# Forget-gate cumulative sums broadcast across partitions as split float32r matmuls in place of one fp32 matmul

A Trainium2 kernel in raw Bass, reviewed for correctness before it was run.

## The reference

~~~python
import jax, jax.numpy as jnp
from jax import lax
import numpy as np
D_MODEL = 1024
BATCH = 1
SEQ = 256
DEPTH = 2
CHUNK = 64
N_A_LAYERS = DEPTH // 2
N_B_LAYERS = DEPTH - N_A_LAYERS
HEAD_DIM = 64
N_HEADS_A = D_MODEL // HEAD_DIM
N_HEADS_B = D_MODEL // HEAD_DIM
N_KV_HEADS_B = 4
GROUP_B = N_HEADS_B // N_KV_HEADS_B
WINDOW = 128
WINDOW_CHUNKS = WINDOW // CHUNK
Q_BLOCK = 128
D_FF = 2816
RMS_EPS = 1e-6
MACARON_WEIGHT = 0.5
N_NORMS = 6
kernel_name = "yoco_fox_swa_sink_macaron"
def rmsnorm(x, g):
    xf = x.astype(jnp.float32)
    y = xf * lax.rsqrt(jnp.mean(xf * xf, axis=-1, keepdims=True) + RMS_EPS)
    return (y * g.astype(jnp.float32)).astype(x.dtype)
def swiglu(h, w_gate, w_up, w_down):
    return (jax.nn.silu(h @ w_gate) * (h @ w_up)) @ w_down
def alibi_slopes(n):
    return 2.0 ** (-8.0 * jnp.arange(1, n + 1, dtype=jnp.float32) / n)
def fox_attention(q, k, v, log_f):
    b, s, h, d = q.shape
    nb = s // Q_BLOCK
    c = jnp.cumsum(log_f, axis=1).transpose(0, 2, 1)
    qb = q.reshape(b, nb, Q_BLOCK, h, d).transpose(1, 0, 2, 3, 4)
    cb = c.reshape(b, h, nb, Q_BLOCK).transpose(2, 0, 1, 3)
    kpos = jnp.arange(s)
    scale = HEAD_DIM ** -0.5
    def block(args):
        qi, ci, i = args
        logits = jnp.einsum('bqhd,bkhd->bhqk', qi, k).astype(jnp.float32) * scale
        logits = logits + ci[..., :, None] - c[:, :, None, :]
        qpos = i * Q_BLOCK + jnp.arange(Q_BLOCK)
        causal = kpos[None, :] <= qpos[:, None]
        logits = jnp.where(causal, logits, -jnp.inf)
        p = jax.nn.softmax(logits, axis=-1).astype(v.dtype)
        return jnp.einsum('bhqk,bkhd->bqhd', p, v)
    out = lax.map(block, (qb, cb, jnp.arange(nb)))
    return out.transpose(1, 0, 2, 3, 4).reshape(b, s, h * d)
def fox_mixer(h, w_in, b_f, w_o):
    b, s, _ = h.shape
    hd = N_HEADS_A * HEAD_DIM
    proj = h @ w_in
    q = proj[..., :hd].reshape(b, s, N_HEADS_A, HEAD_DIM)
    k = proj[..., hd:2 * hd].reshape(b, s, N_HEADS_A, HEAD_DIM)
    v = proj[..., 2 * hd:3 * hd].reshape(b, s, N_HEADS_A, HEAD_DIM)
    log_f = jax.nn.log_sigmoid(proj[..., 3 * hd:].astype(jnp.float32) + b_f.astype(jnp.float32))
    return fox_attention(q, k, v, log_f) @ w_o
def swa_sink_attention(q, k, v, sinks):
    b, s = q.shape[0], q.shape[1]
    nc = s // CHUNK
    w = WINDOW_CHUNKS
    def band(t):
        tc = t.reshape(b, nc, CHUNK, N_KV_HEADS_B, HEAD_DIM)
        tp = jnp.pad(tc, ((0, 0), (w - 1, 0), (0, 0), (0, 0), (0, 0)))
        return jnp.concatenate([tp[:, i:i + nc] for i in range(w)], axis=2)
    kb, vb = band(k), band(v)
    qc = q.reshape(b, nc, CHUNK, N_KV_HEADS_B, GROUP_B, HEAD_DIM)
    logits = jnp.einsum('bnqkgd,bnskd->bnkgqs', qc, kb).astype(jnp.float32) * (HEAD_DIM ** -0.5)
    qi = jnp.arange(CHUNK)
    kj = jnp.arange(w * CHUNK)
    dist = jnp.abs((w - 1) * CHUNK + qi[:, None] - kj[None, :]).astype(jnp.float32)
    slopes = alibi_slopes(N_HEADS_B).reshape(N_KV_HEADS_B, GROUP_B)
    logits = logits - slopes[:, :, None, None] * dist
    key_chunk = jnp.arange(nc)[:, None] - (w - 1) + kj[None, :] // CHUNK
    valid = key_chunk >= 0
    logits = jnp.where(valid[None, :, None, None, None, :], logits, -jnp.inf)
    sink = sinks.astype(jnp.float32).reshape(N_KV_HEADS_B, GROUP_B)[None, None, :, :, None]
    m = jnp.maximum(logits.max(axis=-1), sink)
    e = jnp.exp(logits - m[..., None])
    p = e / (e.sum(axis=-1) + jnp.exp(sink - m))[..., None]
    out = jnp.einsum('bnkgqs,bnskd->bnqkgd', p.astype(vb.dtype), vb)
    return out.reshape(b, s, N_HEADS_B * HEAD_DIM)
def setup_inputs(seed: int = 0) -> dict:
    key = jax.random.key(seed)
    ks = jax.random.split(key, 16)
    D, F = D_MODEL, D_FF
    hd_a = N_HEADS_A * HEAD_DIM
    hd_b = N_HEADS_B * HEAD_DIM
    kv_b = N_KV_HEADS_B * HEAD_DIM
    nrm = lambda k, shape, fan_in: jax.random.normal(k, shape, jnp.float32) * fan_in ** -0.5
    return {
        "x": jax.random.normal(ks[0], (BATCH, SEQ, D), jnp.float32),
        "ffn_w_gate": nrm(ks[1], (DEPTH, 2, D, F), D),
        "ffn_w_up": nrm(ks[2], (DEPTH, 2, D, F), D),
        "ffn_w_down": nrm(ks[3], (DEPTH, 2, F, D), F),
        "norm_g": 1.0 + 0.05 * jax.random.normal(ks[4], (DEPTH, N_NORMS, D), jnp.float32),
        "a_w_in": nrm(ks[5], (N_A_LAYERS, D, 3 * hd_a + N_HEADS_A), D),
        "a_b_f": jax.random.uniform(ks[6], (N_A_LAYERS, N_HEADS_A), jnp.float32, 1.0, 6.0),
        "a_w_o": nrm(ks[7], (N_A_LAYERS, hd_a, D), hd_a),
        "kv_norm_g": 1.0 + 0.05 * jax.random.normal(ks[8], (D,), jnp.float32),
        "b_w_kv": nrm(ks[9], (D, 2 * kv_b), D),
        "b_w_q": nrm(ks[10], (N_B_LAYERS, D, hd_b), D),
        "b_sinks": 0.5 * jax.random.normal(ks[11], (N_B_LAYERS, N_HEADS_B), jnp.float32),
        "b_w_o": nrm(ks[12], (N_B_LAYERS, hd_b, D), hd_b),
    }
def reference(x, ffn_w_gate, ffn_w_up, ffn_w_down, norm_g, a_w_in, a_b_f, a_w_o,
              kv_norm_g, b_w_kv, b_w_q, b_sinks, b_w_o):
    b, s, _ = x.shape
    kv_b = N_KV_HEADS_B * HEAD_DIM
    def macaron_half(x, l, j):
        h = rmsnorm(x, norm_g[l, 4 * j])
        y = swiglu(h, ffn_w_gate[l, j], ffn_w_up[l, j], ffn_w_down[l, j])
        return x + MACARON_WEIGHT * rmsnorm(y, norm_g[l, 4 * j + 1])
    k_shared = None
    v_shared = None
    for l in range(DEPTH):
        x = macaron_half(x, l, 0)
        h = rmsnorm(x, norm_g[l, 2])
        if l < N_A_LAYERS:
            y = fox_mixer(h, a_w_in[l], a_b_f[l], a_w_o[l])
        else:
            j = l - N_A_LAYERS
            q = (h @ b_w_q[j]).reshape(b, s, N_HEADS_B, HEAD_DIM)
            y = swa_sink_attention(q, k_shared, v_shared, b_sinks[j]) @ b_w_o[j]
        x = x + rmsnorm(y, norm_g[l, 3])
        x = macaron_half(x, l, 1)
        if l == N_A_LAYERS - 1:
            kv = rmsnorm(x, kv_norm_g) @ b_w_kv
            k_shared = kv[..., :kv_b].reshape(b, s, N_KV_HEADS_B, HEAD_DIM)
            v_shared = kv[..., kv_b:].reshape(b, s, N_KV_HEADS_B, HEAD_DIM)
    return x
_drawn_inputs = setup_inputs
def setup_inputs(seed=0):
    import zlib
    import numpy as np
    out = dict(_drawn_inputs(seed))
    spreads = {}
    factors = {}
    for name, (base, spread) in spreads.items():
        noise = np.random.default_rng([zlib.crc32(name.encode()), seed]).standard_normal(out[name].shape)
        drawn = base * np.exp(spread * noise) if base else spread * noise
        out[name] = __import__('jax').numpy.asarray(drawn.astype(out[name].dtype))
    for name, factor in factors.items():
        out[name] = (out[name] * factor).astype(out[name].dtype)
    return out
~~~

## The kernel before

This version passed the check below.

Parts that the change does not touch are left out, as marked.

~~~python
from contextlib import ExitStack
import numpy as np
import concourse.bass as bass
from concourse import mybir
F32 = mybir.dt.float32
F32R = mybir.dt.float32r
ALU = mybir.AluOpType
ACT = mybir.ActivationFunctionType
AX = mybir.AxisListType
P = 128
NB = 2
D = 1024
DC = D // P
F = 2816
FC = 256
STEPS = F // FC
DH = 64
H = D // DH
PAIRS = H // 2
KVH = 4
COLS = 512
RING = 3
DMAS = 2
EPS = 1e-6
SEG = 3 * P
MASKED = -1.0e38
FAR = 1.0e38
GAINS = 3
GU = (0, 1)
HT = 2
Y = 4
SC = (0, 1)
PTB = (2, 3)
OT = 4
CB = 6
V0_BANKS = (2, 3)
FIRST_ROWS = (5, 6)
Q1_BANKS = (7, 6)
ROWS = (5, 7)
def constants():
    k, s = np.arange(P)[:, None], np.arange(P)[None, :]
    ident = np.eye(P)
    tri = k <= s
    diag = np.where(s <= k, 0.0, MASKED)
# ... lines 45 to 49 left out
    dist = np.concatenate([band(q0, keys[:, :P]), band(q1, keys)], 1)
    return np.concatenate([ident, tri, np.ones((P, P)), causal, dist], 1).astype(np.float32)
def trunk(nc, x_in, w_gate, w_up, w_down, norm_g, a_w_in, a_b_f, a_w_o, kv_norm_g, b_w_kv, b_w_q,
          b_sinks, b_w_o, tables, out):
    ctx = ExitStack()
    with ctx:
        def sb(name, shape, dt=F32):
            return ctx.enter_context(nc.sbuf_tensor(name, shape, dt))
        def sem(name):
            return ctx.enter_context(nc.semaphore(name))
# ... lines 60 to 69 left out
        ht_lo = sb("ht_lo", [P, 2, NB * P], F32R)
        ht_last_hi = sb("ht_last_hi", [P, 2, NB * P], F32R)
        ht_last_lo = sb("ht_last_lo", [P, 2, NB * P], F32R)
        zeros = sb("zeros", [P, COLS], F32R)
        rows = sb("rows", [P, NB, COLS])
        silu = rows[:, 0, :].rearrange("p (t f) -> p t f", t=NB)
        hid = rows[:, 1, :].rearrange("p (t f) -> p t f", t=NB)
        v_rows = sb("v_rows", [P, NB, D])
        q_t = sb("q_t", [P, PAIRS, NB * P])
        k_t = sb("k_t", [P, PAIRS, NB * P])
        probs = sb("probs", [P, 3, 2, SEG])
        probs_t = sb("probs_t", [P, 2, 2, SEG])
        decay = sb("decay", [P, 2, SEG])
        table = sb("table", [P, 3 * P + 2 * SEG])
        ident, tri, ones = table[:, 0:P], table[:, P:2 * P], table[:, 2 * P:3 * P]
        tri_ones = table[:, P:3 * P]
        causal, dist = table[:, 3 * P:3 * P + SEG], table[:, 3 * P + SEG:]
        wf_raw = sb("wf_raw", [P, DC, H])
        wf_hi = sb("wf_hi", [P, DC, P], F32R)
        wf_lo = sb("wf_lo", [P, DC, P], F32R)
        f_rows = sb("f_rows", [H, NB * P])
        fz = sb("fz", [P, 4, NB, H])
        logf = sb("logf", [P, NB, H])
        c_tok = sb("c_tok", [P, NB, H])
        c_t = sb("c_t", [H, NB * P])
        bf = sb("bf", [P, H])
        sinks = sb("sinks", [P, H])
        half_power = sb("half_power", [P, 1])
        unread = sb("unread", [P, 8])
        ss_y = sb("ss_y", [P, NB, 2])
        ss_x = sb("ss_x", [P, NB])
        r_y = sb("r_y", [P, NB])
        r_x = sb("r_x", [P, NB])
        r_tmp = sb("r_tmp", [P, 2, NB])
        mx = sb("mx", [P, 2, 2, NB])
        neg_mx = sb("neg_mx", [P, 2, 2, NB])
        sums = sb("sums", [P, 2, 2, NB])
        sink_d = sb("sink_d", [P, 2, 2, NB])
        sink_e = sb("sink_e", [P, 2, 2, NB])
        recip = sb("recip", [P, 2, 2, NB])
        ps = ctx.enter_context(nc.psum_tensor("ps", [P, 8, 512], F32))
        raw_landed = [sem(f"raw_landed{i}") for i in range(RING)]
        hi_ready, lo_ready, unit_used = sem("hi_ready"), sem("lo_ready"), sem("unit_used")
        hi_half_ready, lo_half_ready = sem("hi_half_ready"), sem("lo_half_ready")
        x_landed = [sem(f"x_landed{t}") for t in range(NB)]
        gain_landed = [sem(f"gain_landed{i}") for i in range(GAINS)]
        ident_landed, table_landed, small_landed = sem("ident_landed"), sem("table_landed"), sem("small_landed")
        out_done = sem("out_done")
        zeros_ready, wf_hi_ready, wf_ready = sem("zeros_ready"), sem("wf_hi_ready"), sem("wf_ready")
        pool_step, dve_step, act_step = sem("pool_step"), sem("dve_step"), sem("act_step")
        sq_y_ready, r_y_ready, sq_x_ready, r_x_ready = (sem("sq_y_ready"), sem("r_y_ready"), sem("sq_x_ready"),
                                                        sem("r_x_ready"))
        x_ready, xg_ready, xt_raw = sem("x_ready"), sem("xg_ready"), sem("xt_raw")
        xt_hi_ready, xt_ready = sem("xt_hi_ready"), sem("xt_ready")
        gu0_ready, silu_ready, hid_ready, ht_raw = (sem("gu0_ready"), sem("silu_ready"), sem("hid_ready"),
                                                    sem("ht_raw"))
        ht_hi_ready, ht_ready, y0_ready = sem("ht_hi_ready"), sem("ht_ready"), sem("y0_ready")
        f_raw, f_rows_ready, f_t_raw, fz_ready, fe_ready = (sem("f_raw"), sem("f_rows_ready"), sem("f_t_raw"),
                                                            sem("fz_ready"), sem("fe_ready"))
        logf_ready, c_raw, c_ready = sem("logf_ready"), sem("c_raw"), sem("c_ready")
        rows_act, rows_dve, rows_t = sem("rows_act"), sem("rows_dve"), sem("rows_t")
        heads_act, heads_dve = sem("heads_act"), sem("heads_dve")
        cb_raw, decay_ready, sc_raw, logits_done = (sem("cb_raw"), sem("decay_ready"), sem("sc_raw"),
                                                    sem("logits_done"))
        neg_mx_ready, exp_ready, probs_ready = sem("neg_mx_ready"), sem("exp_ready"), sem("probs_ready")
        pt_raw, pt_ready, ot_raw, ot_hi_ready, ot_ready = (sem("pt_raw"), sem("pt_ready"), sem("ot_raw"),
                                                           sem("ot_hi_ready"), sem("ot_ready"))
        N_FFN, N_FOX, N_KV, N_SWA = 3 * STEPS, 16, 2, 8
        U_FFN0 = 0
        U_FOX = U_FFN0 + N_FFN
        U_FFN1 = U_FOX + N_FOX
        U_KV = U_FFN1 + N_FFN
        U_FFN2 = U_KV + N_KV
        U_SWA = U_FFN2 + N_FFN
        U_FFN3 = U_SWA + N_SWA
        U_FFN = [U_FFN0, U_FFN1, U_FFN2, U_FFN3]
        QK = [0, 4, 6, 10]
        V = [2, 8]
        F_OUT, S_OUT = 12, 4
        ROW_ORDER = ["qk0", "v0", "qk1", "qk2", "v1", "qk3", "kv", "q0", "q1"]
        TURN_ORDER = ["qk0", "qk1", "qk2", "qk3", "kv", "q0", "q1"]
        FFN_PREP = [0, 2, 4, 6]
        P_FOX, P_KV, P_SWA = 1, 3, 5
        VERSION = [0, 1, 2, 3, 3, 4, 5]
        GAIN_ROWS = [(0, 0), (0, 1), (0, 2), (0, 3), (0, 4), (0, 5), None, (1, 0), (1, 1), (1, 2), (1, 3), (1, 4),
                     (1, 5)]
        PRE = [0, 2, 4, 6, 7, 9, 11]
        POST = [1, 3, 5, 8, 10, 12]
        BOUNDARY = {1: 0, 2: 1, 3: 2, 5: 3, 6: 4}
        SUBLAYERS = len(POST)
        WEIGHT = [4.0, 1.0, 4.0, 4.0, 1.0, 4.0]
        QS = 2 * NB
# ... lines 162 to 172 left out
        def _(sp):
            def load_gain(m):
# ... lines 175 to 179 left out
                row = GAIN_ROWS[m]
                src = kv_norm_g if row is None else norm_g[row[0], row[1]]
                sp.dma_start(gains[:, m % GAINS, :], src.partition_broadcast(P)).then_inc(gain_landed[m % GAINS], 16)
            def load(u, pieces, i=0):
# ... lines 184 to 283 left out
        def _(act):
# ... lines 285 to 290 left out
            def split(u, i=0):
                act.wait_ge(raw_landed[u % RING], DMAS * 16 * (u // RING + 1) + DMAS * 16 * i)
                if u >= RING or looped(i):
                    act.wait_ge(unit_used, u - RING + 1 + 3 * i)
                nc.scalar.activation(w_hi[:, u % RING], w_raw[:, u % RING], ACT.Copy).then_inc(hi_ready, 1)
            def split_in_halves(u):
                act.wait_ge(raw_landed[u], DMAS * 16)
                nc.scalar.activation(w_hi[:, u, 0:2], w_raw[:, u, 0:2], ACT.Copy).then_inc(hi_half_ready, 1)
                nc.scalar.activation(w_hi[:, u, 2:4], w_raw[:, u, 2:4], ACT.Copy).then_inc(hi_ready, 1)
            squared = []
            def square(src, dst, ready, value, scale=1.0):
# ... lines 302 to 316 left out
            def xt_part(k, t, half):
                n = 2 * t + half
                act.wait_ge(xt_raw, QS * k + n + 1)
                nc.scalar.activation(xt_hi[:, k % 2, 4 * half:4 * half + 4, t * P:(t + 1) * P],
                                     ps[:, n, :].rearrange("p (c t) -> p c t", t=P),
                                     ACT.Copy).then_inc(xt_hi_ready, 1)
            def boundary(b, last_unit, k):
                act.wait_ge(y0_ready, b + 1)
                square_y(b, 0, 0)
                square_y(b, 0, 1)
                if k is not None:
                    split(last_unit + 2)
                    xt_part(k, 0, 0)
                act.wait_ge(unit_used, last_unit + 1)
                square_y(b, 1, 0)
                if k is not None:
                    xt_part(k, 0, 1)
                square_y(b, 1, 1)
                if k is not None:
                    split(last_unit + 3)
                    xt_part(k, 1, 0)
# ... lines 338 to 351 left out
            def ht_part(n, i=0, dst=ht_hi):
                act.wait_ge(ht_raw, n + 1 + i)
                nc.scalar.activation(dst[:, :, :], ps[:, HT, :].rearrange("p (c t) -> p c t", c=2),
                                     ACT.Copy).then_inc(ht_hi_ready, 1)
            def ffn(f):
                u, n = U_FFN[f], STEPS * f
                silu_step(f, u + 1, n, first=True)
                split(u + 3)
                ht_part(n)
# ... lines 361 to 372 left out
            def rows_out(last_unit, dst, bank=ROWS[0]):
                act.wait_ge(unit_used, last_unit + 1)
                act.wait_ge(r_x_ready, NB * VERSION[P_FOX if last_unit < U_FFN1 else P_SWA] + NB)
                nc.scalar.activation(dst, ps[:, bank, :], ACT.Copy, scale=r_x[:, 0:1]).then_inc(rows_act, 1)
            def heads_out(name, dst, scale):
                act.wait_ge(rows_t, made(TURN_ORDER, name))
                nc.scalar.activation(dst, ps[:, turn_banks(name)[0], :].rearrange("p (c t) -> p c t", c=2), ACT.Copy,
                                     scale=scale).then_inc(heads_act, 1)
            def exps(pair):
# ... lines 382 to 390 left out
            def probs_t_out(pair):
# ... lines 392 to 394 left out
                for j in range(2):
                    last = nc.scalar.activation(probs_t[:, pair % 2, j, :], ps[:, PTB[j], 0:SEG], ACT.Copy)
                last.then_inc(pt_ready, 1)
            def ot_part(pair):
                act.wait_ge(ot_raw, pair + 1)
                nc.scalar.activation(xt_hi[:, 0, pair % PAIRS, :], ps[:, ot_bank(pair), 0:NB * P], ACT.Copy)\
                  .then_inc(ot_hi_ready, 1)
            def qk_rows_out(g):
                rows_out(U_FOX + QK[g] + 1, rows[:, 0, :], bank=(ROWS if g else FIRST_ROWS)[0])
            def q_out(g):
                heads_out(f"qk{g}", q_t[:, 2 * g:2 * g + 2, :], DH ** -0.5)
            act.wait_ge(pool_step, 1)
            load_table(ACT.Silu)
            xt_part(0, 0, 0)
            xt_part(0, 0, 1)
            split_in_halves(0)
            xt_part(0, 1, 0)
            xt_part(0, 1, 1)
            split_in_halves(1)
            square_x(0)
            split(2)
            act.dma_start(table[:, P:], tables[:, P:]).then_inc(table_landed, 16)
            act.dma_start(wf_raw[:, :, :], a_w_in[0, :, 3 * D:3 * D + H].rearrange("(k p) h -> p k h", p=P))\
               .then_inc(small_landed, 16)
            act.dma_start(bf[:, :], a_b_f[0].partition_broadcast(P)).then_inc(small_landed, 16)
            act.dma_start(sinks[:, :], b_sinks[0].partition_broadcast(P)).then_inc(small_landed, 16)
            ffn(0)
            U = U_FOX
            act.wait_ge(small_landed, 48)
            act.wait_ge(zeros_ready, 3)
            nc.scalar.activation(wf_hi[:, :, 0:H], wf_raw[:, :, :], ACT.Copy).then_inc(wf_hi_ready, 1)
            boundary(0, U - 1, P_FOX)
            qk_rows_out(0)
            split(U + 3)
            act.wait_ge(f_raw, 1)
            nc.scalar.activation(f_rows[:, :], ps[0:H, 0, 0:NB * P], ACT.Copy).then_inc(f_rows_ready, 1)
            q_out(0)
            split(U + 4)
            act.wait_ge(fz_ready, 1)
            nc.scalar.activation(fz[:, 2], fz[:, 1], ACT.Exp).then_inc(act_step, 1)
            act.wait_ge(act_step, 1)
            nc.scalar.activation(fz[:, 3], fz[:, 2], ACT.Ln, bias=1.0).then_inc(fe_ready, 1)
            split(U + 5)
            act.wait_ge(c_raw, 1)
            nc.scalar.activation(c_t[:, :], ps[0:H, 1, 0:NB * P], ACT.Copy)
            nc.scalar.activation(c_tok[:, :, :], ps[:, 1, NB * P:NB * P + NB * H].rearrange("p (t h) -> p t h", h=H),
                                 ACT.Copy).then_inc(c_ready, 1)
            load_table(ACT.Exp)
            rows_out(U + V[0] + 1, v_rows[:, 0, 0:COLS], bank=V0_BANKS[0])
            split(U + 6)
            exps(0)
            probs_t_out(0)
            split(U + 7)
            exps(1)
            qk_rows_out(1)
            ot_part(0)
            q_out(1)
            probs_t_out(1)
            split(U + 8)
            exps(2)
            ot_part(1)
            probs_t_out(2)
            split(U + 9)
            exps(3)
            qk_rows_out(2)
            ot_part(2)
            q_out(2)
            probs_t_out(3)
            split(U + 10)
# ... lines 464 to 494 left out
            for twin in range(2):
                nc.scalar.activation(rows[:, 0, :].rearrange("p (h s d) -> p h s d", s=2, d=DH)[:, :, twin, :],
                                     ps[:, FIRST_ROWS[0], 0:KVH * DH].rearrange("p (h d) -> p h d", d=DH), ACT.Copy,
                                     scale=r_x[:, 0:1])
            nc.scalar.activation(v_rows[:, 0, 0:KVH * DH], ps[:, FIRST_ROWS[0], KVH * DH:COLS], ACT.Copy,
                                 scale=r_x[:, 0:1]).then_inc(rows_act, 1)
            xt_part(4, 1, 0)
# ... lines 502 to 505 left out
            U = U_SWA
# ... lines 507 to 534 left out
            boundary(5, U_FFN3 + N_FFN - 1, None)
        @block.vector
        def _(dve):
            steps = [0]
# ... lines 539 to 542 left out
            def split(u, i=0):
                dve.wait_ge(hi_ready, u + 1 + 3 * i)
                nc.vector.tensor_tensor(w_lo[:, u % RING], w_raw[:, u % RING], w_hi[:, u % RING].bitcast(F32),
                                        ALU.subtract).then_inc(lo_ready, 1)
            def split_half(u, n):
                part = (slice(None), u % RING, slice(2 * n, 2 * n + 2))
                if n == 0 and u < 2:
                    dve.wait_ge(hi_half_ready, u + 1)
                else:
                    dve.wait_ge(hi_ready, u + 1)
                nc.vector.tensor_tensor(w_lo[part], w_raw[part], w_hi[part].bitcast(F32),
                                        ALU.subtract).then_inc(lo_ready if n else lo_half_ready, 1)
            def gain(m, half):
                dve.wait_ge(gain_landed[m % GAINS], 16 * (m // GAINS + 1))
# ... lines 557 to 576 left out
            def xt_part(k, t, half):
# ... lines 578 to 580 left out
                nc.vector.tensor_tensor(xt_lo[cols], ps[:, n, :].rearrange("p (c t) -> p c t", t=P),
                                        xt_hi[cols].bitcast(F32), ALU.subtract).then_inc(xt_ready, 1)
            def boundary(b, last_unit, k):
                scaled = [output_times_gain(b, 0, half) for half in range(2)]
# ... lines 585 to 607 left out
            def ht_part(n, i=0, hi=ht_hi, lo=ht_lo):
                dve.wait_ge(ht_hi_ready, n + 1 + i)
                nc.vector.tensor_tensor(lo[:, :, :], ps[:, HT, :].rearrange("p (c t) -> p c t", c=2),
                                        hi[:, :, :].bitcast(F32), ALU.subtract).then_inc(ht_ready, 1)
            def ffn(f):
                u, n = U_FFN[f], STEPS * f
# ... lines 614 to 628 left out
            def rows_out(last_unit, dst, bank=ROWS[1]):
                dve.wait_ge(unit_used, last_unit + 1)
                dve.wait_ge(r_x_ready, NB * VERSION[P_FOX if last_unit < U_FFN1 else P_SWA] + NB)
                nc.vector.tensor_scalar(dst, ps[:, bank, :], r_x[:, 1:2], None, ALU.mult).then_inc(rows_dve, 1)
            def heads_out(name, dst, scale):
                dve.wait_ge(rows_t, made(TURN_ORDER, name))
                nc.vector.tensor_scalar(dst, ps[:, turn_banks(name)[1], :].rearrange("p (c t) -> p c t", c=2), scale, None,
                                        ALU.mult).then_inc(heads_dve, 1)
            def logits(pair):
                p, b, s, windowed = pair % PAIRS, pair % 2, pair % 3, pair >= PAIRS
                if not windowed:
                    dve.wait_ge(cb_raw, p + 1)
                    spread = ps[:, CB, :].rearrange("p (h s) -> p h s", h=2)
                    for cols, src in ((slice(0, P), slice(0, P)), (slice(P, SEG), slice(0, 2 * P))):
                        width = cols.stop - cols.start
                        last = nc.vector.scalar_tensor_tensor(
                            out=decay[:, :, cols], in0=spread[:, :, src], scalar=-1.0,
                            in1=causal[:, cols].unsqueeze(1).to_broadcast([P, 2, width]), op0=ALU.mult, op1=ALU.add)
                    last.then_inc(decay_ready, 1)
                    dve.wait_ge(decay_ready, p + 1)
# ... lines 649 to 651 left out
                for j in range(2):
                    h = 2 * p + j
                    if windowed:
                        slope = float(np.float32(2.0) ** np.float32(-8.0 * (h + 1) / H))
                        last = nc.vector.scalar_tensor_tensor(out=probs[:, s, j, :], in0=dist, scalar=-slope,
                                                              in1=ps[:, SC[j], 0:SEG], op0=ALU.mult, op1=ALU.add)
                    else:
                        for t, cols in enumerate((slice(0, P), slice(P, SEG))):
                            last = nc.vector.scalar_tensor_tensor(
                                out=probs[:, s, j, cols], in0=ps[:, SC[j], cols], scalar=c_tok[:, t, h:h + 1],
                                in1=decay[:, j, cols], op0=ALU.add, op1=ALU.add)
                last.then_inc(logits_done, 1)
                dve.wait_ge(logits_done, pair + 1)
                nc.vector.reduce_max(mx[:, b, :, 0], probs[:, s, :, 0:P], AX.X)
                chained(nc.vector.reduce_max(mx[:, b, :, 1], probs[:, s, :, P:SEG], AX.X))
                if windowed:
                    sink = sinks[:, 2 * p:2 * p + 2].unsqueeze(2).to_broadcast([P, 2, NB])
                    chained(nc.vector.tensor_tensor(mx[:, b], mx[:, b], sink, ALU.max))
                    nc.vector.tensor_tensor(sink_d[:, b], sink, mx[:, b], ALU.subtract)
                nc.vector.tensor_scalar(neg_mx[:, b], mx[:, b], -1.0, None, ALU.mult).then_inc(neg_mx_ready, 1)
            def normalise(pair):
                b, s = pair % 2, pair % 3
                dve.wait_ge(exp_ready, pair + 1)
                if pair >= PAIRS:
                    chained(nc.vector.tensor_tensor(sums[:, b], sums[:, b], sink_e[:, b], ALU.add))
                chained(nc.vector.reciprocal(recip[:, b], sums[:, b]))
                for j in range(2):
                    for t, cols in enumerate((slice(0, P), slice(P, SEG))):
                        last = nc.vector.tensor_scalar(probs[:, s, j, cols], probs[:, s, j, cols],
                                                       recip[:, b, j, t:t + 1], None, ALU.mult)
                last.then_inc(probs_ready, 1)
            def ot_part(pair):
                dve.wait_ge(ot_hi_ready, pair + 1)
                nc.vector.tensor_tensor(xt_lo[:, 0, pair % PAIRS, :], ps[:, ot_bank(pair), 0:NB * P],
                                        xt_hi[:, 0, pair % PAIRS, :].bitcast(F32), ALU.subtract).then_inc(ot_ready, 1)
            def qk_rows_out(g):
                rows_out(U_FOX + QK[g] + 1, rows[:, 1, :], bank=(ROWS if g else FIRST_ROWS)[1])
# ... lines 689 to 704 left out
            ffn(0)
            U = U_FOX
            dve.wait_ge(wf_hi_ready, 1)
            dve.wait_ge(table_landed, 16)
            nc.vector.tensor_tensor(wf_lo[:, :, 0:H], wf_raw[:, :, :], wf_hi[:, :, 0:H].bitcast(F32),
                                    ALU.subtract).then_inc(wf_ready, 1)
            boundary(0, U - 1, P_FOX)
            split(U + 2)
            qk_rows_out(0)
            split(U + 3)
            k_out(0)
            dve.wait_ge(f_t_raw, 1)
            f_tok = ps[:, 1, 0:NB * H].rearrange("p (t h) -> p t h", h=H)
            for t in range(NB):
                last = nc.vector.scalar_tensor_tensor(out=fz[:, 0, t, :], in0=f_tok[:, t, :], scalar=r_x[:, t:t + 1],
                                                      in1=bf[:, :], op0=ALU.mult, op1=ALU.add)
            chained(last)
            chained(nc.vector.scalar_tensor_tensor(out=fz[:, 1], in0=fz[:, 0], scalar=-1.0, in1=fz[:, 0],
                                                   op0=ALU.mult, op1=ALU.min))
            nc.vector.tensor_scalar(fz[:, 0], fz[:, 0], 0.0, None, ALU.min).then_inc(fz_ready, 1)
            split(U + 4)
            dve.wait_ge(fe_ready, 1)
            nc.vector.tensor_tensor(logf[:, :, :], fz[:, 0], fz[:, 3], ALU.subtract).then_inc(logf_ready, 1)
            split(U + 5)
            rows_out(U + V[0] + 1, v_rows[:, 1, 0:COLS], bank=V0_BANKS[1])
            logits(0)
            split(U + 6)
            normalise(0)
            logits(1)
            split(U + 7)
            qk_rows_out(1)
            normalise(1)
            ot_part(0)
            k_out(1)
            logits(2)
            split(U + 8)
            normalise(2)
            ot_part(1)
            logits(3)
            split(U + 9)
            qk_rows_out(2)
            normalise(3)
            ot_part(2)
            k_out(2)
            logits(4)
            split(U + 10)
            normalise(4)
            ot_part(3)
            split(U + 11)
# ... lines 754 to 787 left out
            for twin in range(2):
                nc.vector.tensor_scalar(rows[:, 1, :].rearrange("p (h s d) -> p h s d", s=2, d=DH)[:, :, twin, :],
                                        ps[:, FIRST_ROWS[1], 0:KVH * DH].rearrange("p (h d) -> p h d", d=DH), r_x[:, 1:2],
                                        None, ALU.mult)
            nc.vector.tensor_scalar(v_rows[:, 1, 0:KVH * DH], ps[:, FIRST_ROWS[1], KVH * DH:COLS], r_x[:, 1:2], None,
                                    ALU.mult).then_inc(rows_dve, 1)
            xt_part(4, 1, 0)
# ... lines 795 to 798 left out
            U = U_SWA
# ... lines 800 to 832 left out
            for t in range(NB):
                scaled = [output_times_gain(5, t, half) for half in range(2)]
                for half in range(2):
                    residual(5, t, half, scaled[half])
        @block.tensor
        def _(pe):
            def transpose_x(k, t, half):
                pe.wait_ge(xg_ready, QS * k + 2 * t + half + 1)
                for c in range(4):
                    last = nc.tensor.transpose(ps[:, 2 * t + half, c * P:(c + 1) * P],
                                               xg[:, t, (4 * half + c) * P:(4 * half + c + 1) * P], ident)
                last.then_inc(xt_raw, 1)
            def half_unit(u, t, parity, half, bank, chunks=range(4)):
# ... lines 846 to 917 left out
            def clear_y():
                for bank in range(Y, Y + 4):
                    nc.tensor.matmul(ps[:, bank, :], zeros[:, 0:P], zeros[:, :], start=True, stop=False,
                                     skip_group_check=True)
            def transpose_h(n, i=0):
                for t in range(NB):
                    pe.wait_ge(hid_ready, NB * n + t + 1 + NB * i)
                    for c in range(2):
                        last = nc.tensor.transpose(ps[:, HT, (2 * c + t) * P:(2 * c + t + 1) * P],
                                                   hid[:, t, c * P:(c + 1) * P], ident)
                last.then_inc(ht_raw, 1)
            def down_part(u, t, c, hi=ht_hi, lo=ht_lo, stop=False):
                slot, tokens = u % RING, slice(t * P, (t + 1) * P)
                for left, w in ((hi, w_hi), (hi, w_lo), (lo, w_hi)):
                    for half in range(2):
                        last = nc.tensor.matmul(ps[:, Y + 2 * t + half, :], left[:, c, tokens],
                                                w[:, slot, 2 * c + half, :], start=False,
                                                stop=stop and left is lo, skip_group_check=True)
                return last
            def down(u, n, i=0):
# ... lines 938 to 943 left out
            def ffn(f):
# ... lines 945 to 967 left out
                down_part(u + 32, 0, 0, ht_last_hi, ht_last_lo)
                down_part(u + 32, 0, 1, ht_last_hi, ht_last_lo, stop=True).then_inc(y0_ready, 1)
                down_part(u + 31, 1, 1).then_inc(unit_used, 1)
                down_part(u + 32, 1, 0, ht_last_hi, ht_last_lo)
                down_part(u + 32, 1, 1, ht_last_hi, ht_last_lo, stop=True).then_inc(unit_used, 1)
            def rows_done(name):
                pe.wait_ge(rows_act, made(ROW_ORDER, name))
# ... lines 975 to 978 left out
            def turn(name):
                rows_done(name)
                for c in range(4):
                    for t in range(NB):
                        at = ((c % 2) * 2 + t) * P
                        last = nc.tensor.transpose(ps[:, turn_banks(name)[c // 2], at:at + P], rows[:, t, c * P:(c + 1) * P],
                                                   ident)
                last.then_inc(rows_t, 1)
            def forget_gates():
                pe.wait_ge(wf_ready, 1)
                for c in range(DC):
                    for left, right in ((wf_hi, xt_hi), (wf_hi, xt_lo), (wf_lo, xt_hi)):
                        last = nc.tensor.matmul(ps[:, 0, 0:NB * P], left[:, c, :], right[:, P_FOX % 2, c, :],
                                                start=c == 0 and left is wf_hi and right is xt_hi,
                                                stop=c == DC - 1 and left is wf_lo)
                last.then_inc(f_raw, 1)
            def forget_tokens():
                pe.wait_ge(f_rows_ready, 1)
                for t in range(NB):
                    last = nc.tensor.transpose(ps[:, 1, t * H:(t + 1) * H], f_rows[:, t * P:(t + 1) * P],
                                               ident[0:H, 0:H])
                last.then_inc(f_t_raw, 1)
            def forget_sums():
                pe.wait_ge(logf_ready, 1)
                nc.tensor.matmul(ps[0:H, 1, 0:NB * P], logf[:, 0, :], tri_ones, start=True, stop=False)
                nc.tensor.matmul(ps[0:H, 1, P:NB * P], logf[:, 1, :], tri, start=False, stop=True)
                c = ps[:, 1, NB * P:NB * P + NB * H]
                nc.tensor.matmul(c[:, 0:H], tri, logf[:, 0, :], start=True, stop=True)
                nc.tensor.matmul(c[:, H:2 * H], ones, logf[:, 0, :], start=True, stop=False)
                nc.tensor.matmul(c[:, H:2 * H], tri, logf[:, 1, :], start=False, stop=True).then_inc(c_raw, 1)
            def scores(pair):
                p, windowed = pair % PAIRS, pair >= PAIRS
                if not windowed:
                    if p:
                        pe.wait_ge(decay_ready, p)
                    for j in range(2):
                        h = 2 * p + j
                        last = nc.tensor.matmul(ps[:, CB, j * NB * P:(j + 1) * NB * P],
                                                ident[0:H, h:h + 1].to_broadcast([H, P]), c_t[:, :], start=True,
                                                stop=True)
                    last.then_inc(cb_raw, 1)
                if pair == PAIRS + 4:
                    heads_done("q1")
                if pair:
                    pe.wait_ge(logits_done, pair)
                for j in range(2):
                    heads = slice(j * DH, (j + 1) * DH)
                    keys = k_t[heads, p // 2 if windowed else p, :]
                    nc.tensor.matmul(ps[:, SC[j], 0:P], q_t[heads, p, 0:P], keys[:, 0:P], start=True, stop=True)
                    last = nc.tensor.matmul(ps[:, SC[j], P:SEG], q_t[heads, p, P:NB * P], keys, start=True, stop=True)
                last.then_inc(sc_raw, 1)
            def transpose_probs(pair):
                pe.wait_ge(probs_ready, pair + 1)
                if pair:
                    pe.wait_ge(pt_ready, pair)
                for j in range(2):
                    for n in range(3):
                        last = nc.tensor.transpose(ps[:, PTB[j], n * P:(n + 1) * P],
                                                   probs[:, pair % 3, j, n * P:(n + 1) * P], ident)
                last.then_inc(pt_raw, 1)
            def values(pair):
                p = pair % PAIRS
                pe.wait_ge(pt_ready, pair + 1)
                if pair:
# ... lines 1043 to 1045 left out
                for j in range(2):
# ... lines 1047 to 1049 left out
                    pt = probs_t[:, pair % 2, j, :]
                    nc.tensor.matmul(o, v[:, 0, :], pt[:, 0:2 * P], start=True, stop=False)
                    last = nc.tensor.matmul(o[:, P:2 * P], v[:, 1, :], pt[:, 2 * P:SEG], start=False, stop=True)
                last.then_inc(ot_raw, 1)
            def out_part(u, n, t, pairs_done, chunks=range(4)):
                pe.wait_ge(lo_ready, u + n + 1)
                last = PAIRS - 2 if n == 1 and t == 0 else 4 * (n // 2) + chunks[-1] + 1
                pe.wait_ge(ot_ready, pairs_done + last)
                return half_unit(u + n, t, 0, n // 2, Y + 2 * t + 1 - n % 2, chunks)
            def output_rest(u, pairs_done, done=0):
                out_part(u, 2, 0, pairs_done, range(done, 3))
                values(pairs_done + PAIRS - 1)
                out_part(u, 3, 0, pairs_done, range(3))
                out_part(u, 2, 0, pairs_done, range(3, 4))
                out_part(u, 3, 0, pairs_done, range(3, 4)).then_inc(y0_ready, 1)
                out_part(u, 2, 1, pairs_done, range(done, 4)).then_inc(unit_used, 1)
                out_part(u, 3, 1, pairs_done).then_inc(unit_used, 1)
            pe.wait_ge(ident_landed, 16)
            pe.wait_ge(zeros_ready, 3)
            ffn(0)
            pe.wait_ge(table_landed, 16)
            U = U_FOX
            first_units(P_FOX, U + QK[0], 1, FIRST_ROWS)
            forget_gates()
            turn("qk0")
            forget_tokens()
            unit(U + V[0], 1, 0, V0_BANKS)
            forget_sums()
            unit(U + V[0] + 1, 1, 1, V0_BANKS)
            pe.wait_ge(c_ready, 1)
            heads_done("qk0")
            scores(0)
            unit(U + QK[1], 1, 0, ROWS)
            scores(1)
            rows_done("v0")
            transpose_probs(0)
            unit(U + QK[1] + 1, 1, 1, ROWS)
            values(0)
            turn("qk1")
            transpose_probs(1)
            heads_done("qk1")
            scores(2)
            unit(U + QK[2], 1, 0, ROWS)
            values(1)
            scores(3)
            transpose_probs(2)
            unit(U + QK[2] + 1, 1, 1, ROWS)
            values(2)
            turn("qk2")
            transpose_probs(3)
            heads_done("qk2")
            scores(4)
            unit(U + V[1], 1, 0, ROWS)
            values(3)
            transpose_probs(4)
# ... lines 1105 to 1128 left out
            U = U_SWA
# ... lines 1130 to 1168 left out
_INS = ["x", "ffn_w_gate", "ffn_w_up", "ffn_w_down", "norm_g", "a_w_in", "a_b_f", "a_w_o", "kv_norm_g", "b_w_kv",
        "b_w_q", "b_sinks", "b_w_o"]
_OUTS = [((1, NB * P, D), "float32")]
def kernel(**inputs):
# ... lines 1173 to 1178 left out
    for name in [*_INS, "tables"]:
        a = _np.ascontiguousarray(constants() if name == "tables" else inputs[name])
        arrays[f"in_{name}_dram"] = a
        args.append(nc.dram_tensor(f"in_{name}_dram", a.shape, _mybir.dt.from_np(a.dtype), kind="ExternalInput").ap())
    for i, (shape, dtype) in enumerate(_OUTS):
        dt = _mybir.dt.from_np(_np.dtype(dtype))
        args.append(nc.dram_tensor(f"out_{i}_dram", shape, dt, kind="ExternalOutput").ap())
# ... lines 1186 to 1189 left out
~~~

## The change

In the forgetting-attention layer, each head's cumulative log-gate row is spread over all 128 partitions by a one-hot matmul. The change replaces that fp32 matmul with two float32r matmuls that accumulate in PSUM. ScalarE rounds the sums into `c_hi`, VectorE writes the remainder to `c_lo`, and `pick` holds a float32r copy of the 16x16 identity that supplies the one-hot columns. TensorE work per pair becomes cheaper while the two parts together keep nearly full fp32 precision.

~~~diff
--- before.py
+++ after.py
@@ -90,9 +90,11 @@
         f_rows = sb("f_rows", [H, NB * P])
         fz = sb("fz", [P, 4, NB, H])
         logf = sb("logf", [P, NB, H])
         c_tok = sb("c_tok", [P, NB, H])
-        c_t = sb("c_t", [H, NB * P])
+        c_hi = sb("c_hi", [H, NB * P], F32R)
+        c_lo = sb("c_lo", [H, NB * P], F32R)
+        pick = sb("pick", [H, H], F32R)
         bf = sb("bf", [P, H])
         sinks = sb("sinks", [P, H])
         half_power = sb("half_power", [P, 1])
         unread = sb("unread", [P, 8])
@@ -123,8 +125,9 @@
         xt_hi_ready, xt_ready = sem("xt_hi_ready"), sem("xt_ready")
         gu0_ready, silu_ready, hid_ready, ht_raw = (sem("gu0_ready"), sem("silu_ready"), sem("hid_ready"),
                                                     sem("ht_raw"))
         ht_hi_ready, ht_ready, y0_ready = sem("ht_hi_ready"), sem("ht_ready"), sem("y0_ready")
+        c_hi_ready, c_lo_ready = sem("c_hi_ready"), sem("c_lo_ready")
         f_raw, f_rows_ready, f_t_raw, fz_ready, fe_ready = (sem("f_raw"), sem("f_rows_ready"), sem("f_t_raw"),
                                                             sem("fz_ready"), sem("fe_ready"))
         logf_ready, c_raw, c_ready = sem("logf_ready"), sem("c_raw"), sem("c_ready")
         rows_act, rows_dve, rows_t = sem("rows_act"), sem("rows_dve"), sem("rows_t")
@@ -421,8 +424,9 @@
             ffn(0)
             U = U_FOX
             act.wait_ge(small_landed, 48)
             act.wait_ge(zeros_ready, 3)
+            nc.scalar.activation(pick[:, :], ident[0:H, 0:H], ACT.Copy)
             nc.scalar.activation(wf_hi[:, :, 0:H], wf_raw[:, :, :], ACT.Copy).then_inc(wf_hi_ready, 1)
             boundary(0, U - 1, P_FOX)
             qk_rows_out(0)
             split(U + 3)
@@ -435,9 +439,9 @@
             act.wait_ge(act_step, 1)
             nc.scalar.activation(fz[:, 3], fz[:, 2], ACT.Ln, bias=1.0).then_inc(fe_ready, 1)
             split(U + 5)
             act.wait_ge(c_raw, 1)
-            nc.scalar.activation(c_t[:, :], ps[0:H, 1, 0:NB * P], ACT.Copy)
+            nc.scalar.activation(c_hi[:, :], ps[0:H, 1, 0:NB * P], ACT.Copy).then_inc(c_hi_ready, 1)
             nc.scalar.activation(c_tok[:, :, :], ps[:, 1, NB * P:NB * P + NB * H].rearrange("p (t h) -> p t h", h=H),
                                  ACT.Copy).then_inc(c_ready, 1)
             load_table(ACT.Exp)
             rows_out(U + V[0] + 1, v_rows[:, 0, 0:COLS], bank=V0_BANKS[0])
@@ -725,8 +729,11 @@
             split(U + 4)
             dve.wait_ge(fe_ready, 1)
             nc.vector.tensor_tensor(logf[:, :, :], fz[:, 0], fz[:, 3], ALU.subtract).then_inc(logf_ready, 1)
             split(U + 5)
+            dve.wait_ge(c_hi_ready, 1)
+            nc.vector.tensor_tensor(c_lo[:, :], ps[0:H, 1, 0:NB * P], c_hi[:, :].bitcast(F32),
+                                    ALU.subtract).then_inc(c_lo_ready, 1)
             rows_out(U + V[0] + 1, v_rows[:, 1, 0:COLS], bank=V0_BANKS[1])
             logits(0)
             split(U + 6)
             normalise(0)
@@ -1012,11 +1019,12 @@
                     if p:
                         pe.wait_ge(decay_ready, p)
                     for j in range(2):
                         h = 2 * p + j
-                        last = nc.tensor.matmul(ps[:, CB, j * NB * P:(j + 1) * NB * P],
-                                                ident[0:H, h:h + 1].to_broadcast([H, P]), c_t[:, :], start=True,
-                                                stop=True)
+                        for part in (c_hi, c_lo):
+                            last = nc.tensor.matmul(ps[:, CB, j * NB * P:(j + 1) * NB * P],
+                                                    pick[:, h:h + 1].to_broadcast([H, P]), part[:, :],
+                                                    start=part is c_hi, stop=part is c_lo)
                     last.then_inc(cb_raw, 1)
                 if pair == PAIRS + 4:
                     heads_done("q1")
                 if pair:
@@ -1076,8 +1084,9 @@
             unit(U + V[0], 1, 0, V0_BANKS)
             forget_sums()
             unit(U + V[0] + 1, 1, 1, V0_BANKS)
             pe.wait_ge(c_ready, 1)
+            pe.wait_ge(c_lo_ready, 1)
             heads_done("qk0")
             scores(0)
             unit(U + QK[1], 1, 0, ROWS)
             scores(1)
~~~

## The check

The check is the build for the chip, then a run in the instruction-level simulator with its race detector on. The run must end, and the outputs must be finite and agree with the reference within bounds. The ways it can end:

A. it passes
B. a data race: two accesses to the same memory (SBUF, PSUM or DRAM) that nothing orders, a PSUM bank conflict among them
C. a semaphore race: a wait that different increments can meet, or an increment or clear that is not ordered with a wait and can change what the wait sees
D. deadlock or hang: instructions wait on each other for ever, whether the build finds the cycle, the simulator stops, or the run times out
E. NaN or inf turns up in an output or on the way
F. wrong values: finite, but they differ from the reference by more than the check allows
G. a read of memory that was never written or still holds another tile's data, or an access out of bounds
H. the build refuses the kernel: no space, an operand or instruction that the hardware rules do not allow, or a check of the builder such as low-precision accumulation
I. the chip stops the program with an error

## The review, before the run

**Bank 1, the least trusted place.** `forget_sums` leaves the transposed sums in `ps[0:H, 1, 0:256]` and the token-major sums in `ps[:, 1, 256:288]`. ACT reads the first region into `c_hi` and increments `c_hi_ready`. It goes straight on to read the second region into `c_tok`.

DVE waits only for `dve.wait_ge(c_hi_ready, 1)` and then reads `ps[0:H, 1, 0:NB * P]`. Nothing orders that read against the `c_tok` read. The bytes are disjoint and both are reads, but bank 1 and partitions 0-15 are shared.

The Trainium skill's page "PSUM — Partial Sum Buffer" says ScalarE and VectorE reads of one bank and quadrant collide on the chip. A detector that counts two reads as a bank conflict reports B here. One that needs a write in the pair stays quiet. Waiting on `c_ready` instead would close it. In the visible old code, paired ACT and DVE reads use different banks or follow one another, so they do not settle the question.

**Bank 1 against TensorE.** DVE's read follows PE's writes through `c_raw`, ACT and `c_hi_ready`. `scores(0)` overwrites bank 1 (`SC[1]`) only after `c_ready` and `pe.wait_ge(c_lo_ready, 1)`. The unit in between writes banks 2 and 3. Safe.

**`pick`.** ACT writes it with no increment of its own. Later ACT increments, `c_ready` among them, cover it. The old `c_t` relied on the same rule, being followed by `c_tok` with `c_ready`.

Its source `ident` is ordered for ACT through PE: `pe.wait_ge(ident_landed, 16)` precedes the transposes that raise `xt_raw`, which `xt_part(0, ...)` awaits. DVE already reads `bf` on a similar chain through ACT's `small_landed` wait. The later table DMA touches only columns from `P`. Safe.

**`c_hi`, `c_lo`.** Each is written once and in full. DVE reads `c_hi` after its semaphore, and PE reads both after `c_lo_ready`. No reuse, no unwritten bytes.

**Semaphore counts.** `c_hi_ready` and `c_lo_ready` each get one increment and one wait for 1. Neither is in a loop.

**Deadlock.** DVE's new wait needs `c_raw`, so PE must finish `unit(U + V[0])` and `forget_sums`. Those need weight unit U+2 and `logf_ready`, both produced earlier in DVE's stream, which has also done `split(U + 5)` by then. No cycle.

**Bank 6 accumulation.** For head 0, `c_hi` starts and `c_lo` stops over columns 0:256. Head 1 then starts over 256:512. That start clears the bank's bits but not its data, and head 0's group is already closed. Each `c_lo` matmul finds its own columns set and adds. Reuse by the next pair is still held by `decay_ready`.

**Operand rules.** Stationary is [16, 128] with a zero step, moving is [16, 256], and the output starts at partition 0 with 128 partitions. All operands were written as float32r. The padded `wf_hi` suggests a full-column rule for float32r, and M = 128 satisfies it. K = 16 and the zero-step stationary operand are first uses with this dtype in the visible code. The broadcast form itself was accepted in fp32.

**Space.** `c_t` was 1,024 B per partition. The new tensors take 1,024 + 1,024 + 64, a growth of 1,088 B. The visible declarations sum to about 70 KiB. Indexing implies about 134 KiB for weights, `x`, `xg`, `gains`, `xt_*` and `ht_hi`. That is near 205 KiB after the change, against about 208 KiB usable. One omitted declaration line is unaccounted for, so the margin is thin but probably positive.

**Numerics.** 1.0 is exact in `pick`. The remainder is taken against the rounded `c_hi`, and only its own rounding is lost. For sums of tens, that error is far below what the softmax logits would show.

Chances: A 56, B 22, C 1, D 1, E 1, F 3, G 1, H 14, I 1.

Forecast: A

## The result

The version failed with a data race.

~~~text
PsumBankConflict: PSUM bank conflict (core 0): DVE READ(ps) and the earlier Activation READ(ps) both use PSUM bank 1, partitions 0-31, and nothing orders them: the earlier instruction is Activation instruction #105 and engine DVE is only synchronized with Activation instructions through #104. Two engines may not access one 2048-byte PSUM bank within the same 32-partition quadrant at the same time, reads included and whether or not their bytes overlap (here partitions 0-127 on Activation and 0-15 on DVE): the bank is one single-ported RAM per partition and the hardware does not arbitrate. On trn2 the NEFF runs to completion and NRT reports TRAINIUM_NC_ERROR_TYPE_PSUM_COLLISION (NRT_EXEC_COMPLETED_WITH_ERR, code 1004), a colliding read can return corrupted data and a colliding Activation or DVE write is mostly dropped; measured for every pairing of a PE write, an Activation read or write and a DVE read or write in one block, clean across quadrants and across banks. Order the two with a semaphore wait, or put them on different banks. (neuron-cc's scheduler fences such pairs, in a pass concourse does not run; Tile serializes the accesses to each PSUM bank.)
Prior Instruction I-692 : ACT Activation out=[dt.float32@c_tok_set:[[32, 128], [1, 32]]] in=[dt.float32@ps_set+768:[[4096, 128], [1, 32]], 0, 1, 0] func=ActivationFunctionType.Copy  update:S[c_ready]++1
Current Instruction I-1498 : DVE TensorTensor wait:S[c_hi_ready]>=1 out=[dt.float32r@c_lo_set:[[256, 16], [1, 256]]] in=[dt.float32@ps_set+512:[[4096, 16], [1, 256]], dt.float32@c_hi_set:[[256, 16], [1, 256]]] op=AluOpType.subtract  update:S[c_lo_ready]++1
~~~

## The repair

A later version passed the same check. Against the failing version:

~~~diff
--- before.py
+++ after.py
@@ -120,19 +120,19 @@
         zeros_ready, wf_hi_ready, wf_ready = sem("zeros_ready"), sem("wf_hi_ready"), sem("wf_ready")
         pool_step, dve_step, act_step = sem("pool_step"), sem("dve_step"), sem("act_step")
         sq_y_ready, r_y_ready, sq_x_ready, r_x_ready = (sem("sq_y_ready"), sem("r_y_ready"), sem("sq_x_ready"),
                                                         sem("r_x_ready"))
         x_ready, xg_ready, xt_raw = sem("x_ready"), sem("xg_ready"), sem("xt_raw")
         xt_hi_ready, xt_ready = sem("xt_hi_ready"), sem("xt_ready")
         gu0_ready, silu_ready, hid_ready, ht_raw = (sem("gu0_ready"), sem("silu_ready"), sem("hid_ready"),
                                                     sem("ht_raw"))
         ht_hi_ready, ht_ready, y0_ready = sem("ht_hi_ready"), sem("ht_ready"), sem("y0_ready")
-        c_hi_ready, c_lo_ready = sem("c_hi_ready"), sem("c_lo_ready")
+        c_lo_ready = sem("c_lo_ready")
         f_raw, f_rows_ready, f_t_raw, fz_ready, fe_ready = (sem("f_raw"), sem("f_rows_ready"), sem("f_t_raw"),
                                                             sem("fz_ready"), sem("fe_ready"))
         logf_ready, c_raw, c_ready = sem("logf_ready"), sem("c_raw"), sem("c_ready")
         rows_act, rows_dve, rows_t = sem("rows_act"), sem("rows_dve"), sem("rows_t")
         heads_act, heads_dve = sem("heads_act"), sem("heads_dve")
         cb_raw, decay_ready, sc_raw, logits_done = (sem("cb_raw"), sem("decay_ready"), sem("sc_raw"),
                                                     sem("logits_done"))
         neg_mx_ready, exp_ready, probs_ready = sem("neg_mx_ready"), sem("exp_ready"), sem("probs_ready")
         pt_raw, pt_ready, ot_raw, ot_hi_ready, ot_ready = (sem("pt_raw"), sem("pt_ready"), sem("ot_raw"),
@@ -434,19 +434,19 @@
             nc.scalar.activation(f_rows[:, :], ps[0:H, 0, 0:NB * P], ACT.Copy).then_inc(f_rows_ready, 1)
             q_out(0)
             split(U + 4)
             act.wait_ge(fz_ready, 1)
             nc.scalar.activation(fz[:, 2], fz[:, 1], ACT.Exp).then_inc(act_step, 1)
             act.wait_ge(act_step, 1)
             nc.scalar.activation(fz[:, 3], fz[:, 2], ACT.Ln, bias=1.0).then_inc(fe_ready, 1)
             split(U + 5)
             act.wait_ge(c_raw, 1)
-            nc.scalar.activation(c_hi[:, :], ps[0:H, 1, 0:NB * P], ACT.Copy).then_inc(c_hi_ready, 1)
+            nc.scalar.activation(c_hi[:, :], ps[0:H, 1, 0:NB * P], ACT.Copy)
             nc.scalar.activation(c_tok[:, :, :], ps[:, 1, NB * P:NB * P + NB * H].rearrange("p (t h) -> p t h", h=H),
                                  ACT.Copy).then_inc(c_ready, 1)
             load_table(ACT.Exp)
             rows_out(U + V[0] + 1, v_rows[:, 0, 0:COLS], bank=V0_BANKS[0])
             split(U + 6)
             exps(0)
             probs_t_out(0)
             split(U + 7)
             exps(1)
@@ -724,19 +724,19 @@
                                                       in1=bf[:, :], op0=ALU.mult, op1=ALU.add)
             chained(last)
             chained(nc.vector.scalar_tensor_tensor(out=fz[:, 1], in0=fz[:, 0], scalar=-1.0, in1=fz[:, 0],
                                                    op0=ALU.mult, op1=ALU.min))
             nc.vector.tensor_scalar(fz[:, 0], fz[:, 0], 0.0, None, ALU.min).then_inc(fz_ready, 1)
             split(U + 4)
             dve.wait_ge(fe_ready, 1)
             nc.vector.tensor_tensor(logf[:, :, :], fz[:, 0], fz[:, 3], ALU.subtract).then_inc(logf_ready, 1)
             split(U + 5)
-            dve.wait_ge(c_hi_ready, 1)
+            dve.wait_ge(c_ready, 1)
             nc.vector.tensor_tensor(c_lo[:, :], ps[0:H, 1, 0:NB * P], c_hi[:, :].bitcast(F32),
                                     ALU.subtract).then_inc(c_lo_ready, 1)
             rows_out(U + V[0] + 1, v_rows[:, 1, 0:COLS], bank=V0_BANKS[1])
             logits(0)
             split(U + 6)
             normalise(0)
             logits(1)
             split(U + 7)
             qk_rows_out(1)
~~~

## Which parts matter

Each of these was run through the same check:

- only the part of the repair at lines 443 to 443 (from `nc.scalar.activation(c_hi[:, :], ps[0:H, 1, 0:NB * P], ACT.Copy).then_`) of the failing version: deadlocked ("DeadlockException: Deadlock detected! / simulate(): machine quiescent with 28 timeline(s) still parked — deadlock: /   core 0 I-148: parked on SemWait { wait: SyncWait { sync_type: semaphore, id: 104, ant_name: Some("lo_ready"), wait_mode: sem_ge_imm, wait_value: Some(40), wait_reg: None }, receive_overhead_ns: 0 }")
- only the part of the repair at lines 733 to 733 (from `dve.wait_ge(c_hi_ready, 1)`) of the failing version: passed the check

## Why

The fault is in where the new VectorE instruction waits. ScalarE makes two reads of bank 1, one after the other. The first fills `c_hi` from `ps[0:H, 1, 0:NB * P]` and carries `.then_inc(c_hi_ready, 1)`. The second fills `c_tok` from `ps[:, 1, NB * P:NB * P + NB * H]` and carries `.then_inc(c_ready, 1)`.

The added VectorE code has `dve.wait_ge(c_hi_ready, 1)` and then subtracts `c_hi` from `ps[0:H, 1, 0:NB * P]`. That wait covers the first ScalarE read only. As soon as it is met, VectorE may read bank 1 while ScalarE is still reading it for `c_tok`.

The message matches. A bank holds 512 fp32 values per partition, so `ps_set+512` is the start of bank 1 and `ps_set+768` is column 256 of the same bank. ScalarE covers partitions 0-127 and VectorE 0-15, so both use the quadrant of partitions 0-31. Columns 0-255 and 256-287 are disjoint and neither instruction writes `ps`, but the checker's rule includes reads and ignores which bytes are touched. It finds VectorE synchronized through Activation instruction #104. The message names #105 as I-692, the `c_tok` copy, so #104 is the `c_hi` copy before it.

Before the change this pair did not exist. ScalarE alone evacuated these sums, into `c_t` and `c_tok`.

The repair that counts is the wait: `dve.wait_ge(c_ready, 1)` in place of the wait on `c_hi_ready`. `c_ready` is raised by the `c_tok` copy, the later of the two ScalarE reads. VectorE therefore starts after both reads have ended, and after `c_hi` has been written. This is a real ordering of the two accesses, not a way round the checker. Run alone, this one line passed the check.

Removing `.then_inc(c_hi_ready, 1)` and the semaphore's declaration is tidying: after the new wait, nothing needs `c_hi_ready`. Removing the increment alone deadlocked. In VectorE's stream the wait on `c_hi_ready` stands after `split(U + 5)` and before `split(U + 6)`. With no increment left anywhere, VectorE stops there and never raises `c_lo_ready`. TensorE, at `pe.wait_ge(c_lo_ready, 1)` before `scores(0)`, then waits for VectorE.

The one parked wait that is printed fits. `STEPS` is 11, so `U_FOX` is 33. `split(u)` brings `lo_ready` to u + 1, so `split(U + 5)` leaves it at 39. The wait for 40 needs `split(U + 6)`, which lies behind the stopped wait. The message does not say which engine I-148 belongs to, and the other 27 parked timelines are not shown.

TensorE's later overwrite of bank 1 in `scores(0)` plays no part. It was already held by `c_ready` and `c_lo_ready`.

The passing runs also close the questions of space, the zero-step float32r operand with K = 16, and accuracy within the check's bounds. Not run: moving the `c_tok` copy ahead of the `c_hi` copy, or putting the two sums in different banks.

## On a chip

By the Trainium skill's page "PSUM — Partial Sum Buffer" the fault can harm a run on a chip: ScalarE and VectorE reads of one bank and quadrant that overlap in time raise `PSUM_COLLISION`, the run ends with status 1004, and the colliding readers mostly get wrong data, less of it for small reads, and near the edge of the overlap even without the error. Here that could corrupt `c_tok` or `c_lo`. Whether the two short reads would overlap in a given execution depends on timing that no run above shows.

## The review in hindsight

The review named the cause exactly and chose another letter. It wrote "Nothing orders that read against the `c_tok` read", noted the shared bank and partitions, and gave the repair that passed: "Waiting on `c_ready` instead would close it."

The step that went wrong is "One that needs a write in the pair stays quiet." It left open, without support, that the detector might ignore two reads. The skill page on PSUM, which the review itself cited, counts reads against reads. The check's own list puts a PSUM bank conflict among data races. With the pair unordered and that rule known, B should have outweighed A.

The remark that the visible old code does "not settle the question" was right about the detector, but the old code still offered a contrast. In the visible `ht_part` and `ot_part`, VectorE waits on the semaphore attached to ScalarE's only read of that bank in the step. The new code attaches it to the first of two, a break in the pattern that can be seen by reading.

The 14 for H did not come true: space and the operand rules passed in the repaired runs. The deadlock and bank 1 overwrite analyses agree with those runs.

## What to carry to other kernels

When a second engine starts reading a PSUM bank, list every access of the other engines to that bank and quadrant that may still be running or may start meanwhile, and check that each is ordered with the new read. A wait on the access that produces the data needed may leave a later one uncovered, as here. Reads against reads count, and so do disjoint columns. When dropping a semaphore's increment, move its waits in the same change: removing only the increment here deadlocked.
